# A change to a kernel

A Trainium2 kernel in Tile. Each change is traced through the code before it is run; then its result is given, and at the end why.

## The inputs

From the reference program:

~~~python
D_MODEL = 1024
BATCH = 1
SEQ = 512
DEPTH = 1
DEC_BATCH = 1
DEC_SEQ = 1024
PAST_LEN = 128
A_HEADS = 8
A_DK = 128
A_DV = D_MODEL // A_HEADS
A_WK = A_HEADS * A_DK
A_WV = A_HEADS * A_DV
R_HEADS = 8
R_DK = 64
R_DV = 2 * R_DK
R_WK = R_HEADS * R_DK
R_WV = R_HEADS * R_DV
CHUNK = 64
ROPE_BASE = 10000.0
LN_EPS = 1e-5
LOG_FLOOR = 1e-30
NEG_BIG = -1e30
DEEPNORM_ALPHA = (2.0 * DEPTH) ** 0.25
DEEPNORM_BETA = (8.0 * DEPTH) ** -0.25
IN_SEGMENTS = [A_WK, A_WK, A_WK, A_WV, A_WV, R_WK, R_WK, R_WV, R_WV]
VALUE_SEGMENTS = (3, 7)
IN_WIDTH = sum(IN_SEGMENTS)
IN_OFFSETS = [int(v) for v in np.cumsum(IN_SEGMENTS)[:-1]]
kernel_name = 'hybrid_hgrn2_retention_encoder'
F32 = jnp.float32
_first_inputs = setup_inputs
_narrow_inputs = setup_inputs
~~~

The reference program's inputs, by name, type and shape:

~~~text
x_prompt: float32 [1, 512, 1024]
x_sample: float32 [1, 1024, 1024]
c_prompt: float32 [1, 1024]
c_sample: float32 [1, 1024]
w_ada: float32 [1, 1024, 3072]
b_ada: float32 [1, 3072]
w_in: float32 [1, 1024, 8192]
hgrn_lb: float32 [1, 1024]
a_norm_w: float32 [1, 128]
ret_decay: float32 [1, 2, 8]
w_pa: float32 [1, 1024, 1024]
w_pb: float32 [1, 1024, 1024]
w_mg: float32 [1, 1024, 2048]
b_mg: float32 [1, 2048]
w_out: float32 [1, 1024, 1024]
ln_g: float32 [1, 1024]
ln_b: float32 [1, 1024]
~~~

## The kernel

This version passes the check below. Parts that the changes do not touch are left out, as marked.

~~~python
from contextlib import ExitStack
import concourse.bass as bass
import concourse.tile as tile
from concourse import mybir
from concourse._compat import with_exitstack
F32 = mybir.dt.float32
F32R = mybir.dt.float32r
I32 = mybir.dt.int32
AF = mybir.ActivationFunctionType
ALU = mybir.AluOpType
D = 1024
NK = 8
EPS = 1e-5
ALPHA = 2.0 ** 0.25
LEVELS = (1, 2, 4, 8, 16, 32, 64)
def col(ap, n):
    return ap.to_broadcast(n)
class Stream:
    def __init__(self, nc, raw_pool, w_pool, ring, raw_bufs, load):
        self.nc, self.raw_pool, self.w_pool = nc, raw_pool, w_pool
        self.ring, self.raw_bufs, self.load = ring, raw_bufs, load
        self.todo = []
        self.n_load = self.n_split = self.n_got = 0
        self.used = 0
        self.raws = {}
        self.tiles = {}
        self.live = {}
    def add(self, kind, *pieces):
        self.todo.append((kind, pieces))
    def start(self):
        self.flat = [(j, i) for j, (kind, ps) in enumerate(self.todo) for i in range(len(ps))]
        self.pump()
    def pump_loads(self):
        while self.n_load < len(self.flat) and len(self.raws) < self.raw_bufs:
            j, i = self.flat[self.n_load]
            t = self.raw_pool.tile([128, NK, 128], F32, name="raw", tag="raw", bufs=self.raw_bufs)
            self.load(t, self.todo[j][1][i])
            self.raws[j, i] = t
            self.n_load += 1
# ... lines 40 to 46 stand in the diff
        else:
            h = self.w_pool.tile([128, NK, 256], F32R, name="wh", tag="w", bufs=self.ring)
            l = self.w_pool.tile([128, NK, 256], F32R, name="wl", tag="w", bufs=self.ring)
            parts = [(h[:, :, 128 * i:128 * i + 128], l[:, :, 128 * i:128 * i + 128]) for i in range(2)]
            self.tiles[j] = (h, l)
# ... lines 52 to 57 stand in the diff
    def pump(self, limit=99):
        self.pump_loads()
# ... lines 60 to 66 stand in the diff
            self.used += need
            self.n_split += 1
            limit -= 1
    def take(self):
        j = self.n_split
        assert self.todo[j][0] == "x"
        self.n_split += 1
        return self.raws.pop((j, 0))
    def get(self):
        while self.todo[self.n_got][0] == "x":
            self.n_got += 1
        j = self.n_got
        assert j < self.n_split, (j, self.todo[j])
# ... lines 80 to 86 stand in the diff
        self.fn, self.w, self.need = fn, w, need
def interleave(filler, total, stages, marks):
    left = total
    weight = sum(s.w for s in stages)
    i = 0
    credit = 0.0
    for cost in filler:
        left -= cost
# ... lines 95 to 108 left out
        assert stages[i].need is None or stages[i].need in marks
# ... lines 110 to 112 left out
def layer(ctx, tc, x_p, x_s, c_p, c_s, w_ada, b_ada, w_in, hgrn_lb, a_norm_w, ret_decay, w_pa, w_pb, w_mg, b_mg,
          w_out, ln_g, ln_b, ident_d, mask_d, rope_d, dist_d, pos_d, out_p, out_s):
    nc = tc.nc
    V, S, G, T = nc.vector, nc.scalar, nc.gpsimd, nc.tensor
    cp = ctx.enter_context(tc.tile_pool(name="const", bufs=1))
    at = ctx.enter_context(tc.tile_pool(name="at", bufs=2))
    wp = ctx.enter_context(tc.tile_pool(name="wp", bufs=4))
    rp = ctx.enter_context(tc.tile_pool(name="rp", bufs=2))
    up = ctx.enter_context(tc.tile_pool(name="up", bufs=4))
    dp = ctx.enter_context(tc.tile_pool(name="scr", bufs=1, space=bass.MemoryType.DRAM))
    pg = ctx.enter_context(tc.tile_pool(name="pg", bufs=3, space=bass.MemoryType.PSUM))
    pl = ctx.enter_context(tc.tile_pool(name="pl", bufs=2, space=bass.MemoryType.PSUM))
# ... lines 125 to 131 stand in the diff
        return pool.tile(shape, F32, name=name, tag="b", bufs=bufs)
    gbank = lambda shape: bank(pg, shape, "g", 3)
    lbank = lambda shape: bank(pl, shape, "l", 2)
    tbank = lambda shape: bank(pt, shape, "t", 2)
    obank = lambda shape: bank(po, shape, "o", 1)
    ident = cp.tile([128, 128], F32, name="ident")
    mask = cp.tile([128, 5, 32], I32, name="mask")
    rope = cp.tile([128, 8, 2, 64], F32, name="rope")
    vec = cp.tile([128, 65], F32, name="vec")
    csil = cp.tile([128, 16], F32, name="csil")
    sc1 = cp.tile([128, 2, 8], F32, name="sc1")
    shf = cp.tile([128, 2, 8], F32, name="shf")
    gate = cp.tile([128, 2, 8], F32, name="gate")
    oml = cp.tile([128, 8], F32, name="oml")
    lbm = cp.tile([128, 8], F32, name="lbm")
    qsc = cp.tile([128, 8], F32, name="qsc")
    nhalf = cp.tile([128, 8], F32, name="nhalf")
    kd = cp.tile([128, 8, 2], F32, name="kd")
    cd = cp.tile([128, 8], F32, name="cd")
    pos = cp.tile([128, 2], F32, name="pos")
    lgt = cp.tile([128, 24], F32, name="lgt")
# ... lines 153 to 165 stand in the diff
    class Unit:
        pass
    def mk_unit(kind, g, i):
        u = Unit()
        u.kind, u.g, u.i = kind, g, i
        if g == 0:
            u.lanes = [(2 * i, 0), (2 * i + 1, 0)]
            u.seqs = [[(0, c) for c in range(4)], [(1, c) for c in range(4)]]
# ... lines 174 to 179 left out
    groups = [
# ... lines 181 to 183 left out
    def order_pre(u):
        if u.kind == "A":
            for ls in u.wl:
                h = u.lanes[ls[0]][0]
                for seg in range(3):
                    ws.add("f", (w_in, 1024 * seg + 128 * h))
        else:
            for ls in u.wl:
                r = u.lanes[ls[0]][0]
                ws.add("t", (w_in, 5120 + 128 * r), (w_in, 5632 + 128 * r))
    def order_mid(u):
        if u.kind == "A":
            for ls in u.wl:
                h = u.lanes[ls[0]][0]
                ws.add("t", (w_in, 3072 + 128 * h), (w_in, 4096 + 128 * h))
        else:
            for base in (6144, 7168):
# ... lines 201 to 209 stand in the diff
                order_pre(us[i + 1])
# ... lines 211 to 225 stand in the diff
        n = 0
        for k in range(NK):
            for wi, ai in ((0, 1), (1, 0), (0, 0)):
                T.matmul(ps, w[wi][:, k, :], a[ai](k), start=n == 0, stop=n == 3 * NK - 1)
                n += 1
                if n % 6 == 0 and n < 3 * NK:
                    yield 6 * 0.216
        yield 6 * 0.216
    def gemm_t(ps, w, a, t0):
# ... lines 235 to 246 left out
    def init_lane(u, l):
        h = u.lanes[l][0]
        X = u.X[l]
        u.T[l] = {}
        T1 = u.T[l][1] = sb("T1", [128, 2, 512])
        for d, x in ((0, 2), (1, 1)):
            V.tensor_scalar(out=T1[:, d, :], in0=X[:, x, :], scalar1=oml[:, h:h + 1], scalar2=lbm[:, h:h + 1],
                            op0=ALU.mult, op1=ALU.add)
        ks = u.ks[l] = sb("KM", [128, 512])
# ... lines 256 to 286 stand in the diff
            j, w = ws.get()
            for l in ls:
                u.Vt[l] = sb("V", [128, 4, 128])
                u.Gt[l] = sb("G", [128, 4, 128])
                b = u.lanes[l][1]
                for c in range(0, 4, 2):
                    ps = gbank([128, 2, 256])
                    for e in range(2):
                        yield from gemm_t(ps[:, e, :], w, u_t(u.g, b), 128 * (c + e))
                    S.activation(out=u.Vt[l][:, c:c + 2, :], in_=ps[:, :, 0:128], func=AF.Copy)
                    t = sb("sg", [128, 2, 128])
# ... lines 298 to 303 left out
    def mix(u, l, h):
        KM = u.KM[l] = sb("KM", [128, 512])
        K4 = halves(KM, h)
        S.activation(out=K4[:, :, 0, :], in_=halves(u.X[l][:, 0, :], h)[:, :, 0, :], func=AF.Copy)
        S.activation(out=K4[:, :, 1, :], in_=halves(u.X[l][:, 3, :], h)[:, :, 1, :], func=AF.Copy)
    def update(u, l, h):
        X, Th = u.X[l], u.T[l][h]
        P = 512 // (2 * h)
# ... lines 312 to 316 left out
        T2 = u.T[l][2 * h] = sb(f"T{2 * h}", [128, 2, P])
        G.tensor_tensor(out=T2, in0=Tv[:, :, :, 0], in1=Tv[:, :, :, 1], op=ALU.mult)
# ... lines 319 to 321 left out
    def lv_small(u, l, h):
        def fn():
# ... lines 324 to 332 left out
                u.Dt[l] = sb("D", [128, 4, 32])
# ... lines 334 to 343 left out
                A = u.At[l] = sb("A", [128, 4, 128])
# ... lines 345 to 349 left out
        def fn():
            ps = lbank([128, 4, 128])
            X, A = u.X[l], u.At[l]
            quads = []
            for b0 in range(0, 128, 2 * h):
                quads += [(b0, b0 + h, 0, 2), (b0 + h, b0, 3, 1)]
            for c in range(4):
                for s0, t0, kx, qx in quads:
                    T.matmul(ps[s0:s0 + h, c, t0:t0 + h], X[:, kx, 128 * c + s0:128 * c + s0 + h],
                             X[:, qx, 128 * c + t0:128 * c + t0 + h], start=True, stop=True, tile_position=(0, s0))
            for s0, t0, _, _ in quads:
                S.activation(out=A[s0:s0 + h, :, t0:t0 + h], in_=ps[s0:s0 + h, :, t0:t0 + h], func=AF.Copy)
            update(u, l, h)
# ... lines 363 to 370 left out
    def stages_A(u):
        st = []
# ... lines 373 to 379 left out
            def fn():
                ps = tbank([128, 4, 128])
                m = 0
                for (_, f, _, b, _) in pairs[n]:
                    for x, (l, c) in ((0, f), (3, b)):
                        T.transpose(ps[:, m, :], u.X[l][:, x, 128 * c:128 * c + 128], ident)
                        m += 1
                kt = kts[n] = sb("Kt", [128, 4, 128])
                S.activation(out=kt[:, 0:m, :], in_=ps[:, 0:m, :], func=AF.Copy)
            return fn
        def kvs(n):
            def fn():
                if n == 0:
                    for l in range(2):
                        u.St[l] = sb("S", [128, 2, 4, 128])
                kt = kts.pop(n)
                ps = tbank([128, 4, 128])
                m = 0
                for (_, f, _, b, _) in pairs[n]:
                    for l, c in (f, b):
                        T.matmul(ps[:, m, :], kt[:, m, :], u.Vt[l][:, c, :], start=True, stop=True)
                        m += 1
                m = 0
                for (i, f, f2, b, b2) in pairs[n]:
                    for d, (l, c), (l2, c2) in ((0, f, f2), (1, b, b2)):
                        dst = u.St[l2][:, d, c2, :]
                        if i == 0:
                            V.tensor_copy(out=dst, in_=ps[:, m, :])
                        else:
                            V.scalar_tensor_tensor(out=dst, in0=u.St[l][:, d, c, :],
                                                   scalar=u.T[l][128][:, d, c:c + 1], in1=ps[:, m, :],
                                                   op0=ALU.mult, op1=ALU.add)
                        m += 1
# ... lines 413 to 420 left out
        def o_lane(l):
            def fn():
# ... lines 423 to 433 left out
                junk = sb("sg", [128, 4, 128])
                ss = sb("D", [128, 8])
# ... lines 436 to 439 left out
                G.tensor_tensor(out=ss[:, 4:8], in0=ss[:, 0:4], in1=nhalf[:, 0:4], op=ALU.pow)
                y = ys[l] = sb("y", [128, 4, 128])
                for c in range(4):
                    V.scalar_tensor_tensor(out=y[:, c, :], in0=ps[:, c, :], scalar=ss[:, 4 + c:5 + c],
                                           in1=u.Gt[l][:, c, :], op0=ALU.mult, op1=ALU.mult)
            return fn
        def yt_lane(l):
            def fn():
                y = ys.pop(l)
# ... lines 449 to 458 stand in the diff
    def pre_R(u):
        u.X, u.Vt, u.Gt, u.St, u.C = {}, {}, {}, {}, {}
        for ls in u.wl:
            j, w = ws.get()
            for l in ls:
                b = u.lanes[l][1]
                X = u.X[l] = sb("X", [128, 4, 384])
# ... lines 466 to 471 left out
                        t = sb("sg", [128, 2, 256])
# ... lines 473 to 488 left out
        for part in range(2):
# ... lines 490 to 494 left out
                        u.Vt[l] = sb("T1", [128, 4, 256])
# ... lines 496 to 502 left out
                            t = sb("sg", [128, 2, 256])
                            S.activation(out=t, in_=ps, func=AF.Sigmoid)
                            gt = u.Gt[l, c // 2] = sb("T2" if l == 0 else "G", [128, 2, 256])
# ... lines 506 to 516 left out
            u.C[l] = sb("KM", [128, 2, 2, 128])
            nc.sync.dma_start(u.C[l], retc[2 * r:2 * r + 2].rearrange("h p a t -> p h a t"))
    def stages_R(u):
        st = [Stage(lambda: load_C(u), w=0.1)]
# ... lines 521 to 523 left out
            def fn():
                (i, f, _, b, _) = steps[n]
                kt = kds[n] = sb("Kt", [128, 2, 2, 64])
                for d, (l, c) in ((0, f), (1, b)):
                    r = u.lanes[l][0]
                    G.tensor_tensor(out=kt[:, :, d, :],
                                    in0=u.X[l][:, c, 256:384].rearrange("p (a b) -> p a b", a=2),
                                    in1=kd[:, 2 * r:2 * r + 2, d:d + 1].to_broadcast([128, 2, 64]), op=ALU.mult)
            return fn
        def kv(n):
            def fn():
                if n == 0:
                    for l in range(2):
                        u.St[l] = sb("S", [128, 4, 2, 128])
# ... lines 538 to 550 left out
                for d, (l, c), (l2, c2) in ((0, f, f2), (1, b, b2)):
                    r = u.lanes[l][0]
                    P = slice(64 * d, 64 * d + 64)
# ... lines 554 to 567 left out
            def fn():
                qk = []
                for e in range(2):
                    c = 2 * p + e
                    ps = tbank([128, 3, 128])
                    for i in range(3):
                        T.transpose(ps[:, i, :], u.X[l][:, c, 128 * i:128 * i + 128], ident)
                    t = sb("q", [128, 3, 128])
                    S.activation(out=t, in_=ps, func=AF.Copy)
                    qk.append(t)
                hold["qk", l, p] = qk
                qd = hold["qd", l, p] = sb("V", [128, 2, 2, 128])
                for e in range(2):
                    G.tensor_tensor(out=qd[:, e], in0=qk[e][:, 0:2, :], in1=u.C[l][:, :, 1, :], op=ALU.mult)
            return fn
        def am(l, p):
            def fn():
                qk = hold.pop(("qk", l, p))
                At = hold["A", l, p] = sb("A", [128, 2, 2, 128])
                for h in range(2):
                    ps = lbank([128, 2, 128])
                    P = slice(64 * h, 64 * h + 64)
                    for e in range(2):
                        T.matmul(ps[:, e, :], qk[e][P, 2, :], qk[e][P, h, :], start=True, stop=True,
                                 tile_position=(64 * h, 0))
                    V.tensor_tensor(out=At[:, :, h, :], in0=ps,
                                    in1=u.C[l][:, h, 0:1, :].to_broadcast([128, 2, 128]), op=ALU.mult)
            return fn
        def oo(l, p):
            def fn():
                At, qd = hold.pop(("A", l, p)), hold.pop(("qd", l, p))
                gt = u.Gt[l, p]
# ... lines 600 to 606 left out
                ss = sb("D", [128, 4, 16])
# ... lines 608 to 617 left out
                for i in range(4):
                    S.activation(out=y[:, i // 2, i % 2, :], in_=ps[:, i // 2, i % 2, :], func=AF.Identity,
                                 scale=ss[:, i, 9:10], bias=ss[:, i, 11:12])
                G.tensor_tensor(out=y, in0=y, in1=gt.rearrange("p a (b c) -> p a b c", b=2), op=ALU.mult)
            return fn
        def yt(l, p):
            def fn():
                y = hold.pop(("y", l, p))
                ps = tbank([128, 2, 2, 128])
# ... lines 627 to 637 stand in the diff
        seq = {}
        for i, (l, p) in enumerate(cps):
            seq.setdefault(2 * i, []).append(Stage(tq(l, p)))
            seq.setdefault(2 * i + 1, []).append(Stage(am(l, p)))
            seq.setdefault(2 * i + 3, []).append(Stage(oo(l, p), need=(u, "g", l, p)))
            seq.setdefault(2 * i + 6, []).append(Stage(yt(l, p)))
        for i in sorted(seq):
            st += seq[i][::-1]
        return st
    def gates(g):
# ... lines 648 to 693 stand in the diff
            nc.sync.dma_start(hs[i], xs[g][t0:t0 + 128, :])
        gt = [sb("V", [128, 512], name="gt") for _ in range(2)]
        lg = [sb("G", [128, 512], name="lg") for _ in range(2)]
        lb = [sb("KM", [128, 512], name="lb") for _ in range(2)]
        gflat = gated[8 * g:8 * g + 8].rearrange("a b -> (a b)").rearrange("(o n) -> o n", o=1)
        for i in range(2):
            c = slice(512 * i, 512 * i + 512)
            nc.sync.dma_start(gt[i], gflat[:, c].to_broadcast([128, 512]))
# ... lines 702 to 738 stand in the diff
    def new_u(g):
# ... lines 740 to 766 stand in the diff
        nc.sync.dma_start(rows[8:16, :], c_s.rearrange("o (k p) -> (o k) p", p=128))
        nc.sync.dma_start(rows[16:40, :], b_ada.rearrange("o (k p) -> (o k) p", p=128))
        nc.sync.dma_start(rows[40:48, :], hgrn_lb.rearrange("o (k p) -> (o k) p", p=128))
# ... lines 770 to 787 stand in the diff
        tmp = sb("G", [128, 3, 8], name="tmp")
        lb8 = vec[:, 40:48]
        V.tensor_tensor(out=tmp[:, 0], in0=lb8, in1=lb8, op=ALU.subtract)
        S.activation(out=tmp[:, 0], in_=tmp[:, 0], func=AF.Exp)
        V.reciprocal(out=tmp[:, 1], in_=tmp[:, 0])
        V.tensor_tensor(out=tmp[:, 0], in0=tmp[:, 0], in1=tmp[:, 1], op=ALU.mult)
        V.tensor_tensor(out=tmp[:, 2], in0=tmp[:, 0], in1=tmp[:, 0], op=ALU.subtract)
# ... lines 795 to 800 stand in the diff
        S.activation(out=e[:, 1], in_=e[:, 0], func=AF.Exp)
        V.tensor_scalar(out=e[:, 2], in0=e[:, 1], scalar1=2.0, scalar2=None, op0=ALU.add)
        V.reciprocal(out=e[:, 2], in_=e[:, 2])
        V.tensor_tensor(out=e[:, 1], in0=e[:, 1], in1=e[:, 2], op=ALU.mult)
        V.tensor_tensor(out=e[:, 2], in0=e[:, 1], in1=e[:, 1], op=ALU.mult)
        V.memset(e[:, 3], 2.0 / 19)
        for n in (17, 15, 13, 11, 9, 7, 5, 3, 1):
            V.tensor_tensor(out=e[:, 3], in0=e[:, 3], in1=e[:, 2], op=ALU.mult)
            V.tensor_scalar(out=e[:, 3], in0=e[:, 3], scalar1=2.0 / n, scalar2=None, op0=ALU.add)
        V.tensor_tensor(out=e[:, 3], in0=e[:, 3], in1=e[:, 1], op=ALU.mult)
        V.tensor_scalar(out=e[:, 4], in0=lgt, scalar1=0.0, scalar2=None, op0=ALU.min)
        V.tensor_tensor(out=lgt, in0=e[:, 4], in1=e[:, 3], op=ALU.subtract)
        for d in range(2):
            S.activation(out=kd[:, :, d], in_=lgt[:, 8 * d:8 * d + 8], func=AF.Exp, scale=pos[:, d:d + 1])
        S.activation(out=cd, in_=lgt[:, 16:24], func=AF.Exp, scale=128.0)
        for h in range(8):
            t = sb("sg", [128, 4, 128])
            c = sb("A", [128, 2, 128], name="rc")
            for d in range(2):
                S.activation(out=t[:, d], in_=dist[:, d], func=AF.Exp, scale=lgt[:, 8 * d + h:8 * d + h + 1])
            S.activation(out=t[:, 2], in_=posq, func=AF.Exp, scale=lgt[:, 16 + h:17 + h])
            for d in range(2):
                G.tensor_tensor(out=t[:, d], in0=t[:, d], in1=dist[:, 2 + d], op=ALU.mult)
# ... lines 824 to 854 stand in the diff
        return mid_A(u) if u.kind == "A" else mid_R(u)
    def chain(*gens):
        for g_ in gens:
            yield from g_
    PRE = {"A": 31.1, "R": 20.9}
    MID = {"A": 20.9, "R": 41.9}
    def run(gen):
        for _ in gen:
# ... lines 863 to 873 stand in the diff
                    nx = us[i + 1]
# ... lines 875 to 890 stand in the diff
    import numpy as np
    ident = np.eye(128, dtype=np.float32)
    s, t = np.arange(32)[:, None], np.arange(32)[None, :]
    mask = np.stack([(s // (2 * h) == t // (2 * h)) & (s // h != t // h) for h in LEVELS[:5]], 1)
    mask = np.tile(mask.astype(np.int32), (4, 1, 1))
    inv = (10000.0 ** (-np.arange(0, 64, 2, dtype=np.float64) / 64)).astype(np.float32)
    ang = (np.arange(1024, dtype=np.float32)[:, None] * inv[None, :]).astype(np.float64)
    cos, sin = np.cos(ang).astype(np.float32), np.sin(ang).astype(np.float32)
    rope = np.stack([np.concatenate([cos, cos], 1), np.concatenate([-sin, sin], 1)], 1)
    s, t = np.arange(128)[:, None], np.arange(128)[None, :]
    dist = np.stack([np.maximum(t - s, 0), np.maximum(s - t, 0), (t >= s) * 0.125, (s >= t) * 0.125])
    posq = np.concatenate([np.tile(t + 1, (64, 1)), np.tile(128 - t, (64, 1))], 0)
    pos = np.concatenate([posq, 127 - s, s], 1)
    f = np.float32
    return {"ident": ident, "mask": mask, "rope": rope.astype(f), "dist": dist.astype(f), "pos": pos.astype(f)}
def kernel(**inputs):
# ... lines 907 to 911 left out
    def give(name, a):
        arrays[name] = a
        args.append(nc.dram_tensor(name, a.shape, mybir.dt.from_np(a.dtype), kind="ExternalInput").ap())
# ... lines 915 to 922 left out
    for i, s in enumerate(shapes):
        args.append(nc.dram_tensor(f"out_{i}", s[1:], F32, kind="ExternalOutput").ap())
# ... lines 925 to 928 left out
~~~

## The check

Each version is built for the chip and then run in the instruction-level simulator with its race detector on. The run must end, and the outputs must be finite and agree with the reference within bounds. A version can fail by a data race, a semaphore race, a deadlock, NaN or inf, wrong values, a read of memory that it has not written, or a refusal by the build. The simulator fills memory that was never written with NaN and refuses most reads of bytes that still belong to an earlier tile. Tile gives a tile its slot at its first write; tiles of one tag take their slots in the order in which the code first writes them, while other ready work may be reordered; a deadlock over slots is found when the kernel is built.

## Change 1, to the kernel above

~~~diff
--- before.py
+++ after.py
@@ -40,7 +40,11 @@
     def split(self, j):
         nc = self.nc
         kind, ps = self.todo[j]
-        if kind == "f":
+        if kind == "k":
+            w = self.w_pool.tile([128, 2, 768], F32R, name="wk", tag="w", bufs=self.ring)
+            parts = [(w[:, 0], w[:, 1])]
+            self.tiles[j] = (w[:, 0], w[:, 1])
+        elif kind == "f":
             w = self.w_pool.tile([128, 2, NK, 128], F32R, name="w", tag="w", bufs=self.ring)
             parts = [(w[:, 0], w[:, 1])]
             self.tiles[j] = (w[:, 0], w[:, 1])
@@ -52,6 +56,8 @@
         for i, (hi, lo) in enumerate(parts):
             self.pump_loads()
             raw = self.raws.pop((j, i))
+            if kind == "k":
+                raw = raw.rearrange("p k n -> p (k n)")[:, 0:768]
             nc.scalar.activation(out=hi, in_=raw, func=AF.Copy)
             nc.vector.tensor_tensor(out=lo, in0=raw, in1=hi.bitcast(F32), op=ALU.subtract)
             self.pump_loads()
@@ -60,7 +66,7 @@
         while self.n_split < len(self.todo) and limit > 0:
             if self.todo[self.n_split][0] == "x":
                 break
-            need = 1 if self.todo[self.n_split][0] == "f" else 2
+            need = 2 if self.todo[self.n_split][0] == "t" else 1
             if self.used + need > self.ring:
                 break
             self.split(self.n_split)
@@ -80,7 +86,7 @@
         self.n_got += 1
         return j, self.tiles.pop(j)
     def done(self, j):
-        self.used -= 1 if self.todo[j][0] == "f" else 2
+        self.used -= 2 if self.todo[j][0] == "t" else 1
         self.pump()
 class Stage:
     def __init__(self, fn, w=1.0, need=None):
@@ -125,7 +131,7 @@
     pt = ctx.enter_context(tc.tile_pool(name="pt", bufs=2, space=bass.MemoryType.PSUM))
     po = ctx.enter_context(tc.tile_pool(name="po", bufs=1, space=bass.MemoryType.PSUM))
     BUFS = {"X": 4, "T1": 2, "T2": 2, "T4": 2, "T8": 2, "T16": 2, "T32": 2, "T64": 2, "T128": 2, "KM": 2, "q": 2,
-            "D": 2, "A": 2, "V": 3, "G": 3, "sg": 2, "Kt": 2, "S": 2, "y": 2, "yT": 1}
+            "D": 2, "A": 2, "V": 3, "G": 3, "sg": 2, "Kt": 2, "S": 2, "y": 2, "yT": 2}
     def sb(tag, shape, dt=F32, name=None):
         return at.tile(shape, dt, name=name or tag, tag=tag, bufs=BUFS[tag])
     def bank(pool, shape, name, bufs):
@@ -153,13 +159,14 @@
     retc = dp.tile([8, 128, 2, 128], F32, name="retc")
     gated = dp.tile([16, 128], F32, name="gated")
     NT = (512, 1024)
-    yd = [dp.tile([16, 128, NT[g]], F32, name=f"yd{g}") for g in range(2)]
+    yd = [dp.tile([2, 2, 128, 8, NT[g]], F32R, name=f"yd{g}") for g in range(2)]
     gd = [dp.tile([16, 128, NT[g]], F32, name=f"gd{g}") for g in range(2)]
     xs, outs = (x_p, x_s), (out_p, out_s)
     def load_w(t, piece):
         src, c0 = piece
-        if src is x_s:
-            nc.sync.dma_start(t.rearrange("p k n -> p (k n)"), src[c0:c0 + 128, :])
+        if src is None:
+            nc.sync.dma_start(t.rearrange("p k n -> p (k n)")[:, 0:768].rearrange("p (s c) -> p s c", s=3),
+                              w_in[c0:c0 + 128, 0:3072].rearrange("p (s c) -> p s c", s=3)[:, :, 0:256])
             return
         nc.sync.dma_start(t, src[:, c0:c0 + 128].rearrange("(k p) n -> p k n", p=128))
     ws = Stream(nc, rp, wp, 4, 2, load_w)
@@ -201,9 +208,19 @@
                 for ls in u.wl:
                     r = u.lanes[ls[0]][0]
                     ws.add("t", (w_in, base + 256 * r), (w_in, base + 256 * r + 128))
+    LEAD = 4
+    p_order = [(0, n) for n in range(LEAD)]
+    for n in range(8):
+        p_order.append((1, n))
+        if n + LEAD < 8:
+            p_order.append((0, n + LEAD))
     for g in range(2):
         us = groups[g]
-        order_pre(us[0])
+        if g == 0:
+            for k in range(NK):
+                ws.add("k", (None, 128 * k))
+        else:
+            order_pre(us[0])
         for i, u in enumerate(us):
             order_mid(u)
             if i + 1 < len(us):
@@ -211,15 +228,13 @@
         for b in range(NT[g] // 512):
             for n in range(16):
                 ws.add("f", (w_mg, 128 * n))
+                if g == 0 and n < 8:
+                    ws.add("x", (w_ada, 2048 + 128 * n))
         for b in range(NT[g] // 512):
-            for n in range(8):
-                ws.add("f", (w_pa, 128 * n))
-                ws.add("f", (w_pb, 128 * n))
+            for part, n in p_order:
+                ws.add("f", ((w_pa, w_pb)[part], 128 * n))
             for n in range(4):
                 ws.add("t", (w_out, 256 * n), (w_out, 256 * n + 128))
-                if g == 0 and n > 0:
-                    for i in ((), (0, 1), (2, 3), (4, 5, 6, 7))[n]:
-                        ws.add("x", (x_s, 128 * i))
     marks = set()
     uh = {}
     def gemm_f(ps, w, a):
@@ -256,31 +271,33 @@
         G.tensor_tensor(out=ks, in0=X[:, 0, :], in1=X[:, 3, :], op=ALU.add)
         for d, x in ((0, 2), (1, 1)):
             V.tensor_tensor(out=X[:, x, :], in0=T1[:, d, :], in1=u.q[l], op=ALU.mult)
+    def evac(u, l, seg, ps):
+        h = u.lanes[l][0]
+        if seg == 0:
+            u.X[l] = sb("X", [128, 4, 512])
+            t = sb("sg", [128, 512])
+            S.activation(out=t, in_=ps, func=AF.Sigmoid)
+            u.q[l] = sb("q", [128, 512])
+            V.scalar_tensor_tensor(out=u.q[l], in0=ps, scalar=qsc[:, h:h + 1], in1=t, op0=ALU.mult, op1=ALU.mult)
+        else:
+            ip, im = ((2, 0), (1, 3))[seg - 1]
+            S.activation(out=u.X[l][:, ip, :], in_=ps, func=AF.Sigmoid)
+            S.activation(out=u.X[l][:, im, :], in_=ps, func=AF.Sigmoid, scale=-1.0)
+            if seg == 2:
+                init_lane(u, l)
+    def prep_A(u):
+        u.X, u.q, u.T, u.ks, u.KM, u.Dt, u.At = [{} for _ in range(7)]
+        u.Vt, u.Gt, u.St = {}, {}, {}
     def pre_A(u):
         g = u.g
-        u.X, u.q, u.T, u.ks, u.KM, u.Dt, u.At, u.lv = [{} for _ in range(8)]
-        u.Vt, u.Gt, u.St = {}, {}, {}
+        prep_A(u)
         for ls in u.wl:
-            h = u.lanes[ls[0]][0]
             for seg in range(3):
                 j, w = ws.get()
                 for l in ls:
-                    if seg == 0:
-                        u.X[l] = sb("X", [128, 4, 512])
                     ps = gbank([128, 512])
                     yield from gemm_f(ps, w, u_f(g, u.lanes[l][1]))
-                    if seg == 0:
-                        t = sb("sg", [128, 512])
-                        S.activation(out=t, in_=ps, func=AF.Sigmoid)
-                        u.q[l] = sb("q", [128, 512])
-                        V.scalar_tensor_tensor(out=u.q[l], in0=ps, scalar=qsc[:, h:h + 1], in1=t, op0=ALU.mult,
-                                               op1=ALU.mult)
-                    else:
-                        ip, im = ((2, 0), (1, 3))[seg - 1]
-                        S.activation(out=u.X[l][:, ip, :], in_=ps, func=AF.Sigmoid)
-                        S.activation(out=u.X[l][:, im, :], in_=ps, func=AF.Sigmoid, scale=-1.0)
-                        if seg == 2:
-                            init_lane(u, l)
+                    evac(u, l, seg, ps)
                 ws.done(j)
     def mid_A(u):
         for wi, ls in enumerate(u.wl):
@@ -449,10 +466,15 @@
                 ps = tbank([128, 4, 128])
                 for c in range(4):
                     T.transpose(ps[:, c, :], y[:, c, :], ident)
-                yt = sb("yT", [128, 4, 128])
-                S.activation(out=yt, in_=ps, func=AF.Copy, scale=vec[:, 64:65])
+                pf = ps.rearrange("p c t -> p (c t)")
                 h, b = u.lanes[l]
-                S.dma_start(yd[u.g][h, :, 512 * b:512 * b + 512], yt.rearrange("p c t -> p (c t)"))
+                hi = sb("yT", [128, 512], F32R)
+                lo = sb("yT", [128, 512], F32R)
+                S.activation(out=hi, in_=pf, func=AF.Copy, scale=vec[:, 64:65])
+                V.scalar_tensor_tensor(out=lo, in0=pf, scalar=vec[:, 64:65], in1=hi.bitcast(F32), op0=ALU.mult,
+                                       op1=ALU.subtract)
+                for i, a in ((0, hi), (1, lo)):
+                    nc.gpsimd.dma_start(yd[u.g][0, i, :, h, 512 * b:512 * b + 512].bitcast(F32), a.bitcast(F32))
             return fn
         st += [Stage(o_lane(0)), Stage(o_lane(1)), Stage(yt_lane(0)), Stage(yt_lane(1))]
         return st
@@ -627,11 +649,15 @@
                 for e in range(2):
                     for h in range(2):
                         T.transpose(ps[:, h, e, :], y[:, e, h, :], ident)
-                yT = sb("yT", [128, 2, 256])
-                S.activation(out=yT, in_=ps.rearrange("p h e t -> p h (e t)"), func=AF.Copy)
+                pf = ps.rearrange("p h e t -> p h (e t)")
                 r, b = u.lanes[l]
                 t0 = 512 * b + 256 * p
-                S.dma_start(yd[u.g][8 + 2 * r:10 + 2 * r, :, t0:t0 + 256].rearrange("h p t -> p h t"), yT)
+                hi = sb("yT", [128, 2, 256], F32R)
+                lo = sb("yT", [128, 2, 256], F32R)
+                S.activation(out=hi, in_=pf, func=AF.Copy)
+                V.tensor_tensor(out=lo, in0=pf, in1=hi.bitcast(F32), op=ALU.subtract)
+                for i, a in ((0, hi), (1, lo)):
+                    nc.gpsimd.dma_start(yd[u.g][1, i, :, 2 * r:2 * r + 2, t0:t0 + 256].bitcast(F32), a.bitcast(F32))
             return fn
         cps = [(l, p) for l in range(2) for p in range(2)]
         n = len(cps)
@@ -648,46 +674,60 @@
         for b in range(NT[g] // 512):
             for n in range(16):
                 j, w = ws.get()
+                if g == 0 and n < 8:
+                    ada_cols(gbank([128, 4]), ws.take(), gate[:, :, n], 16 + n, 1.0)
+                    ws.pump()
+                if n == 8 and (g == 0 or b == 1):
+                    load_y(g, 0, 0)
                 ps = gbank([128, 512])
                 yield from gemm_f(ps, w, u_f(g, b))
                 t = sb("sg", [128, 512])
                 S.activation(out=t, in_=ps, func=AF.Sigmoid, bias=vec[:, 48 + n:49 + n])
                 S.dma_start(gd[g][n, :, 512 * b:512 * b + 512], t)
                 ws.done(j)
+        if g == 0:
+            ps = gbank([128, 128])
+            T.transpose(ps[0:16, :], gate.rearrange("p a b -> p (a b)"), ident)
+            t = sb("sg", [128, 128], name="gT")
+            V.tensor_copy(out=t[0:16, :], in_=ps[0:16, :])
+            S.dma_start(gated, t[0:16, :])
     yb = {}
     def load_y(g, b, part):
-        hi = up.tile([128, 8, 512], F32R, name="yh", tag="u", bufs=4)
-        lo = up.tile([128, 8, 512], F32R, name="yl", tag="u", bufs=4)
-        yb[part] = (hi, lo)
-        for k in range(8):
-            t = sb("Kt", [128, 512])
-            nc.sync.dma_start(t, yd[g][8 * part + k, :, 512 * b:512 * b + 512])
-            S.activation(out=hi[:, k, :], in_=t, func=AF.Copy)
-            V.tensor_tensor(out=lo[:, k, :], in0=t, in1=hi[:, k, :].bitcast(F32), op=ALU.subtract)
+        yb[part] = []
+        for i in range(2):
+            t = up.tile([128, 8, 512], F32R, name="y2", tag="u", bufs=4)
+            nc.sync.dma_start(t.bitcast(F32), yd[g][part, i, :, :, 512 * b:512 * b + 512].bitcast(F32))
+            yb[part].append(t)
     def pblock(g, b, st):
         st["s"] = {}
-        for n in range(8):
-            if n % 4 == 0:
-                st["s"][n // 4] = (sb("X", [128, 4, 512], F32R, name="sh"), sb("X", [128, 4, 512], F32R, name="sl"))
-            ga = sb("y", [128, 512], name="ga")
-            nc.sync.dma_start(ga, gd[g][n, :, 512 * b:512 * b + 512])
-            gr = sb("q", [128, 512], name="gr")
-            nc.sync.dma_start(gr, gd[g][8 + n, :, 512 * b:512 * b + 512])
-            ts_ = []
-            for part, gt in ((0, ga), (1, gr)):
-                j, w = ws.get()
-                ps = gbank([128, 512])
-                yield from gemm_f(ps, w, [lambda k, p=p, part=part: yb[part][p][:, k, :] for p in range(2)])
+        gt = {}
+        def load_g(i):
+            if i < len(p_order):
+                part, n = p_order[i]
+                gt[i] = sb(("y", "q")[part], [128, 512], name="gt")
+                nc.sync.dma_start(gt[i], gd[g][8 * part + n, :, 512 * b:512 * b + 512])
+        load_g(0)
+        ta = {}
+        for i, (part, n) in enumerate(p_order):
+            load_g(i + 1)
+            j, w = ws.get()
+            ps = gbank([128, 512])
+            yield from gemm_f(ps, w, [lambda k, p=p, part=part: yb[part][p][:, k, :] for p in range(2)])
+            if part == 0:
+                t = ta[n] = sb(("Kt", "T2")[n % 2], [128, 512], name="ta")
+            else:
                 t = sb("sg", [128, 512])
-                V.tensor_tensor(out=t, in0=ps, in1=gt, op=ALU.mult)
-                ts_.append(t)
-                ws.done(j)
-            s = sb("A", [128, 512], name="s")
-            G.tensor_tensor(out=s, in0=ts_[0], in1=ts_[1], op=ALU.add)
-            hi, lo = st["s"][n // 4]
-            S.activation(out=hi[:, n % 4, :], in_=s, func=AF.Copy)
-            V.tensor_tensor(out=lo[:, n % 4, :], in0=s, in1=hi[:, n % 4, :].bitcast(F32), op=ALU.subtract)
-    def oblock(g, b, st):
+            V.tensor_tensor(out=t, in0=ps, in1=gt.pop(i), op=ALU.mult)
+            ws.done(j)
+            if part == 1:
+                if n % 4 == 0:
+                    st["s"][n // 4] = (sb("X", [128, 4, 512], F32R, name="sh"), sb("X", [128, 4, 512], F32R, name="sl"))
+                s = sb("A", [128, 512], name="s")
+                G.tensor_tensor(out=s, in0=ta.pop(n), in1=t, op=ALU.add)
+                hi, lo = st["s"][n // 4]
+                S.activation(out=hi[:, n % 4, :], in_=s, func=AF.Copy)
+                V.tensor_tensor(out=lo[:, n % 4, :], in0=s, in1=hi[:, n % 4, :].bitcast(F32), op=ALU.subtract)
+    def oblock(g, b, st, last):
         hs = [sb("T1" if i < 2 else "S", [128, 1024], name="h") for i in range(4)]
         for i in range(4):
             t0 = 512 * b + 128 * i
@@ -702,37 +742,44 @@
             nc.sync.dma_start(lg[i], ln_g[:, c].to_broadcast([128, 512]))
             nc.sync.dma_start(lb[i], ln_b[:, c].to_broadcast([128, 512]))
         ap_s = [lambda k, t0, p=p: st["s"][k // 4][p][:, k % 4, t0:t0 + 128] for p in range(2)]
+        stat = cp.tile([128, 4, 28], F32, name="stat", tag="stat")
+        def finish(i):
+            def fn():
+                h, ss = hs[i], stat[:, i]
+                V.bn_aggr(ss[:, 24:26], ss[:, 0:24].rearrange("p (a b) -> p a b", a=4))
+                G.tensor_scalar(out=ss[:, 26:27], in0=ss[:, 25:26], scalar1=EPS, scalar2=None, op0=ALU.add)
+                G.tensor_tensor(out=ss[:, 27:28], in0=ss[:, 26:27], in1=nhalf[:, 0:1], op=ALU.pow)
+                for q in range(2):
+                    hq = h[:, 512 * q:512 * q + 512]
+                    V.scalar_tensor_tensor(out=hq, in0=hq, scalar=ss[:, 24:25], in1=lg[q], op0=ALU.subtract,
+                                           op1=ALU.mult)
+                t0 = 512 * b + 128 * i
+                for q in range(2):
+                    hq = h[:, 512 * q:512 * q + 512]
+                    V.scalar_tensor_tensor(out=hq, in0=hq, scalar=ss[:, 27:28], in1=lb[q], op0=ALU.mult, op1=ALU.add)
+                    nc.gpsimd.dma_start(outs[g][t0:t0 + 128, 512 * q:512 * q + 512], hq)
+            return fn
+        def epi(n, i, ps):
+            m = ps.shape[1]
+            t = sb("sg", [128, m, 256])
+            gg = gt[n // 2][:, 256 * (n % 2):256 * (n % 2) + 256].rearrange("p (o c) -> p o c", o=1)
+            V.tensor_tensor(out=t, in0=ps, in1=gg.to_broadcast([128, m, 256]), op=ALU.mult)
+            for e in range(m):
+                h = hs[i + e][:, 256 * n:256 * n + 256]
+                V.scalar_tensor_tensor(out=h, in0=h, scalar=ALPHA, in1=t[:, e, :], op0=ALU.mult, op1=ALU.add)
+                V.bn_stats(stat[:, i + e, 6 * n:6 * n + 6], h)
         for n in range(4):
             j, w = ws.get()
-            for i in range(0, 4, 2):
-                ps = gbank([128, 2, 256])
-                for e in range(2):
+            step = 1 if last and n == 3 else 2
+            for i in range(0, 4, step):
+                ps = gbank([128, step, 256])
+                for e in range(step):
                     yield from gemm_t(ps[:, e, :], w, ap_s, 128 * (i + e))
-                t = sb("sg", [128, 2, 256])
-                gg = gt[n // 2][:, 256 * (n % 2):256 * (n % 2) + 256].rearrange("p (o c) -> p o c", o=1)
-                V.tensor_tensor(out=t, in0=ps, in1=gg.to_broadcast([128, 2, 256]), op=ALU.mult)
-                for e in range(2):
-                    h = hs[i + e][:, 256 * n:256 * n + 256]
-                    V.scalar_tensor_tensor(out=h, in0=h, scalar=ALPHA, in1=t[:, e, :], op0=ALU.mult, op1=ALU.add)
-                if n == 3:
-                    for e in range(2):
-                        h = hs[i + e]
-                        ss = sb("D", [128, 32])
-                        for q in range(2):
-                            V.bn_stats(ss[:, 6 * q:6 * q + 6], h[:, 512 * q:512 * q + 512])
-                        V.bn_aggr(ss[:, 12:14], ss[:, 0:12].rearrange("p (a b) -> p a b", a=2))
-                        G.tensor_scalar(out=ss[:, 14:15], in0=ss[:, 13:14], scalar1=EPS, scalar2=None, op0=ALU.add)
-                        G.tensor_tensor(out=ss[:, 15:16], in0=ss[:, 14:15], in1=nhalf[:, 0:1], op=ALU.pow)
-                        G.tensor_tensor(out=ss[:, 16:17], in0=ss[:, 12:13], in1=ss[:, 15:16], op=ALU.mult)
-                        G.tensor_scalar(out=ss[:, 17:18], in0=ss[:, 16:17], scalar1=-1.0, scalar2=None, op0=ALU.mult)
-                        S.activation(out=h, in_=h, func=AF.Identity, scale=ss[:, 15:16], bias=ss[:, 17:18])
-                        for q in range(2):
-                            hq = h[:, 512 * q:512 * q + 512]
-                            V.tensor_tensor(out=hq, in0=hq, in1=lg[q], op=ALU.mult)
-                            G.tensor_tensor(out=hq, in0=hq, in1=lb[q], op=ALU.add)
-                        t0 = 512 * b + 128 * (i + e)
-                        S.dma_start(outs[g][t0:t0 + 128, :], h)
+                epi(n, i, ps)
+                if step == 1:
+                    finish(i)()
             ws.done(j)
+        st["finish"] = [] if last else [Stage(finish(i)) for i in range(4)]
     def split_u(g, b, t32, dst):
         S.activation(out=dst(uh[g, b, 0]), in_=t32, func=AF.Copy)
         V.tensor_tensor(out=dst(uh[g, b, 1]), in0=t32, in1=dst(uh[g, b, 0]).bitcast(F32), op=ALU.subtract)
@@ -740,27 +787,39 @@
         for b in range(NT[g] // 512):
             for p in range(2):
                 uh[g, b, p] = up.tile([128, 8, 512], F32R, name="u", tag="u", bufs=4)
-    def u_stage(g, b, i):
+    xt = {}
+    def load_x(i):
+        if i < 8:
+            for q, tag in ((0, "Kt"), (1, "T2")):
+                xt[i, q] = sb(tag, [128, 512], name="xt")
+                nc.sync.dma_start(xt[i, q], x_s[128 * i:128 * i + 128, 512 * q:512 * q + 512])
+    def u_stage(i):
         def fn():
-            xt = ws.take().rearrange("p k n -> p (k n)")
-            for k0 in (0, 4):
+            if i == 0:
+                load_x(0)
+            load_x(i + 1)
+            b, t0 = i // 4, 128 * (i % 4)
+            for q in range(2):
+                k0 = 4 * q
+                x = xt.pop((i, q))
                 ps = tbank([128, 4, 128])
                 for k in range(4):
-                    T.transpose(ps[:, k, :], xt[:, 128 * (k0 + k):128 * (k0 + k) + 128], ident)
-                t32 = sb("yT" if k0 else "y", [128, 4, 128])
+                    T.transpose(ps[:, k, :], x[:, 128 * k:128 * k + 128], ident)
+                t32 = sb("y", [128, 4, 128])
                 for k in range(4):
-                    V.tensor_scalar(out=t32[:, k, :], in0=ps[:, k, :], scalar1=sc1[:, g, k0 + k:k0 + k + 1],
-                                    scalar2=shf[:, g, k0 + k:k0 + k + 1], op0=ALU.mult, op1=ALU.add)
-                split_u(g, b, t32, lambda a: a[:, k0:k0 + 4, 128 * i:128 * i + 128])
-            ws.pump()
+                    sc, sh = sc1[:, 1, k0 + k:k0 + k + 1], shf[:, 1, k0 + k:k0 + k + 1]
+                    if k < 2:
+                        V.tensor_scalar(out=t32[:, k, :], in0=ps[:, k, :], scalar1=sc, scalar2=sh, op0=ALU.mult,
+                                        op1=ALU.add)
+                    else:
+                        S.activation(out=t32[:, k, :], in_=ps[:, k, :], func=AF.Identity, scale=sc, bias=sh)
+                split_u(1, b, t32, lambda a: a[:, k0:k0 + 4, t0:t0 + 128])
         return fn
-    def ada_block(dst, j, add):
-        t = sb("X", [128, 8, 128], name="wa")
-        nc.sync.dma_start(t, w_ada[:, 128 * j:128 * j + 128].rearrange("(k p) n -> p k n", p=128))
-        ps = obank([128, 2])
+    def ada_cols(ps, t, dst, j, add):
         for k in range(8):
-            T.matmul(ps, t[:, k, :], csil.rearrange("p (g k) -> p g k", g=2)[:, :, k], start=k == 0, stop=k == 7)
-        V.tensor_scalar(out=dst, in0=ps, scalar1=vec[:, 16 + j:17 + j], scalar2=add, op0=ALU.add, op1=ALU.add)
+            T.matmul(ps[:, 0:2], t[:, k, :], csil.rearrange("p (g k) -> p g k", g=2)[:, :, k], start=k == 0,
+                     stop=k == 7)
+        V.tensor_scalar(out=dst, in0=ps[:, 0:2], scalar1=vec[:, 16 + j:17 + j], scalar2=add, op0=ALU.add, op1=ALU.add)
     def startup():
         rows = sb("KM", [128, 128], name="rows")
         nc.sync.dma_start(rows[0:8, :], c_p.rearrange("o (k p) -> (o k) p", p=128))
@@ -770,18 +829,20 @@
         nc.sync.dma_start(rows[48:64, :], b_mg.rearrange("o (k p) -> (o k) p", p=128))
         nc.sync.dma_start(rows[64:65, :], a_norm_w)
         nc.sync.dma_start(ident, ident_d)
-        nc.scalar.dma_start(mask, mask_d)
-        nc.scalar.dma_start(rope, rope_d.rearrange("(t p) a c -> p t a c", p=128))
-        nc.scalar.dma_start(pos, pos_d[:, 128:130])
-        dist = sb("G", [128, 5, 128], name="dist") if False else cp.tile([128, 4, 128], F32, name="dist")
-        posq = sb("G", [128, 128], name="posq")
-        nc.scalar.dma_start(dist, dist_d.rearrange("a p t -> p a t"))
-        nc.scalar.dma_start(posq, pos_d[:, 0:128])
-        rdb = ret_decay.rearrange("l d h -> l (d h)")
-        nc.scalar.dma_start(lgt[:, 0:16], rdb.to_broadcast([128, 16]))
-        nc.scalar.dma_start(lgt[0:64, 16:24], rdb[:, 0:8].to_broadcast([64, 8]))
-        nc.scalar.dma_start(lgt[64:128, 16:24], rdb[:, 8:16].to_broadcast([64, 8]))
         G.memset(nhalf, -0.5)
+        wa, xk = {}, {}
+        def loads(k):
+            if k < NK:
+                wa[k] = sb("X", [128, 2, 8, 128], name="wa")
+                for i, c0 in ((0, 1024), (1, 0)):
+                    nc.sync.dma_start(wa[k][:, i], w_ada[:, c0 + 128 * k:c0 + 128 * k + 128].rearrange(
+                        "(k p) n -> p k n", p=128))
+                xk[k] = sb("V", [128, 4, 128], name="xk")
+                nc.sync.dma_start(xk[k], x_p[:, 128 * k:128 * k + 128].rearrange("(t p) c -> p t c", p=128))
+        loads(0)
+        ws.start()
+        loads(1)
+        loads(2)
         ps = tbank([128, 128])
         T.transpose(ps[:, 0:65], rows[0:65, :], ident[0:65, 0:65])
         V.tensor_copy(out=vec, in_=ps[:, 0:65])
@@ -795,6 +856,57 @@
         V.tensor_scalar(out=oml, in0=tmp[:, 2], scalar1=-1.0, scalar2=1.0, op0=ALU.mult, op1=ALU.add)
         V.tensor_scalar(out=lbm, in0=tmp[:, 2], scalar1=1e-30, scalar2=None, op0=ALU.max)
         V.tensor_scalar(out=qsc, in0=oml, scalar1=128.0 ** -0.5, scalar2=None, op0=ALU.mult)
+        sg = sb("D", [128, 16], name="csg")
+        S.activation(out=sg, in_=vec[:, 0:16], func=AF.Sigmoid)
+        V.tensor_tensor(out=csil, in0=vec[:, 0:16], in1=sg, op=ALU.mult)
+        u0 = groups[0][0]
+        prep_A(u0)
+        new_u(0)
+        acc = {}
+        for l, mk in ((0, gbank), (1, lbank)):
+            for seg in range(3):
+                acc[l, seg] = (obank if (l, seg) == (1, 2) else mk)([128, 512])
+        def products(k):
+            j, w = ws.get()
+            for l in range(2):
+                for seg in range(3):
+                    n0 = 256 * seg + 128 * l
+                    for n, (wi, ai) in enumerate(((0, 1), (1, 0), (0, 0))):
+                        T.matmul(acc[l, seg], w[wi][:, n0:n0 + 128], uh[0, 0, ai][:, k, :],
+                                 start=k == 0 and n == 0, stop=k == 7 and n == 2)
+            ws.done(j)
+        for k in range(NK):
+            t = wa.pop(k)
+            ps = tbank([128, 2, 2])
+            ada_cols(ps[:, 0], t[:, 0], sc1[:, :, k], 8 + k, 1.0)
+            ada_cols(ps[:, 1], t[:, 1], shf[:, :, k], k, 0.0)
+            ps = tbank([128, 4, 128])
+            x = xk.pop(k)
+            for i in range(4):
+                T.transpose(ps[:, i, :], x[:, i, :], ident)
+            t32 = sb("y", [128, 512], name="t32")
+            V.tensor_scalar(out=t32, in0=ps.rearrange("p a b -> p (a b)"), scalar1=sc1[:, 0, k:k + 1],
+                            scalar2=shf[:, 0, k:k + 1], op0=ALU.mult, op1=ALU.add)
+            split_u(0, 0, t32, lambda a: a[:, k, :])
+            loads(k + 3)
+            if k:
+                products(k - 1)
+        products(NK - 1)
+        for l in range(2):
+            for seg in range(3):
+                evac(u0, l, seg, acc.pop((l, seg)))
+    def retention_consts():
+        nc.scalar.dma_start(mask, mask_d)
+        nc.scalar.dma_start(rope, rope_d.rearrange("(t p) a c -> p t a c", p=128))
+        nc.scalar.dma_start(pos, pos_d[:, 128:130])
+        dist = sb("S", [128, 4, 128], name="dist")
+        posq = sb("S", [128, 128], name="posq")
+        nc.scalar.dma_start(dist, dist_d.rearrange("a p t -> p a t"))
+        nc.scalar.dma_start(posq, pos_d[:, 0:128])
+        rdb = ret_decay.rearrange("l d h -> l (d h)")
+        nc.scalar.dma_start(lgt[:, 0:16], rdb.to_broadcast([128, 16]))
+        nc.scalar.dma_start(lgt[0:64, 16:24], rdb[:, 0:8].to_broadcast([64, 8]))
+        nc.scalar.dma_start(lgt[64:128, 16:24], rdb[:, 8:16].to_broadcast([64, 8]))
         e = sb("D", [128, 5, 24], name="e")
         V.tensor_scalar(out=e[:, 0], in0=lgt, scalar1=-1.0, scalar2=None, op0=ALU.mult)
         V.tensor_tensor(out=e[:, 0], in0=e[:, 0], in1=lgt, op=ALU.min)
@@ -824,31 +936,6 @@
             G.tensor_tensor(out=c[:, 0], in0=t[:, 0], in1=t[:, 1], op=ALU.add)
             G.tensor_scalar(out=c[:, 1], in0=t[:, 2], scalar1=0.125, scalar2=None, op0=ALU.mult)
             nc.gpsimd.dma_start(retc[h], c)
-        sg = sb("D", [128, 16], name="csg")
-        S.activation(out=sg, in_=vec[:, 0:16], func=AF.Sigmoid)
-        V.tensor_tensor(out=csil, in0=vec[:, 0:16], in1=sg, op=ALU.mult)
-        xt = [sb("T1" if i < 2 else "S", [128, 1024], name="xt") for i in range(4)]
-        for i in range(4):
-            nc.sync.dma_start(xt[i], xs[0][128 * i:128 * i + 128, :])
-        new_u(0)
-        for k in range(8):
-            ada_block(sc1[:, :, k], 8 + k, 1.0)
-            ada_block(shf[:, :, k], k, 0.0)
-            ps = tbank([128, 4, 128])
-            for i in range(4):
-                T.transpose(ps[:, i, :], xt[i][:, 128 * k:128 * k + 128], ident)
-            t32 = sb("y", [128, 512], name="t32")
-            V.tensor_scalar(out=t32, in0=ps.rearrange("p a b -> p (a b)"), scalar1=sc1[:, 0, k:k + 1],
-                            scalar2=shf[:, 0, k:k + 1], op0=ALU.mult, op1=ALU.add)
-            split_u(0, 0, t32, lambda a: a[:, k, :])
-    def gate_stage():
-        for k in range(8):
-            ada_block(gate[:, :, k], 16 + k, 1.0)
-        ps = tbank([128, 128])
-        T.transpose(ps[0:16, :], gate.rearrange("p a b -> p (a b)"), ident)
-        t = sb("D", [128, 128], name="gT")
-        V.tensor_copy(out=t[0:16, :], in_=ps[0:16, :])
-        S.dma_start(gated, t[0:16, :])
     def pre(u):
         return pre_A(u) if u.kind == "A" else pre_R(u)
     def mid(u):
@@ -863,11 +950,12 @@
             pass
     with tc.manual_schedule():
         startup()
-        ws.start()
-        gate_stage()
+        retention_consts()
+        more = []
         for g in range(2):
             us = groups[g]
-            run(pre(us[0]))
+            if g:
+                interleave(pre(us[0]), 12.0, more, marks)
             for i, u in enumerate(us):
                 st = stages_A(u) if u.kind == "A" else stages_R(u)
                 if i + 1 < len(us):
@@ -875,16 +963,22 @@
                     interleave(chain(mid(u), pre(nx)), MID[u.kind] + PRE[nx.kind], st, marks)
                 else:
                     interleave(chain(mid(u), gates(g)), MID[u.kind] + 60.0, st, marks)
-            for b in range(NT[g] // 512):
+            more = []
+            nb = NT[g] // 512
+            for b in range(nb):
                 st = {}
-                load_y(g, b, 0)
-                load_y(g, b, 1)
-                run(pblock(g, b, st))
+                if b == 0:
+                    load_y(g, 0, 1)
+                interleave(pblock(g, b, st), 83.0, more, marks)
                 stages = []
                 if g == 0:
                     new_u(1)
-                    stages = [Stage(u_stage(1, i // 4, i % 4), w=0.6 if i < 4 else 1.0) for i in range(8)]
-                interleave(oblock(g, b, st), 42.0, stages, marks)
+                    stages = [Stage(u_stage(i)) for i in range(8)]
+                elif b == 0:
+                    load_y(g, 1, 0)
+                    load_y(g, 1, 1)
+                interleave(oblock(g, b, st, g == 1 and b == nb - 1), 42.0, stages, marks)
+                more = st["finish"]
 _INS = ["x_prompt", "x_sample", "c_prompt", "c_sample", "w_ada", "b_ada", "w_in", "hgrn_lb", "a_norm_w", "ret_decay",
         "w_pa", "w_pb", "w_mg", "b_mg", "w_out", "ln_g", "ln_b"]
 def _constants():
~~~

### Trace

1. Hunks in order.
- `split`/`pump`/`done`: new kind "k", tag "w", tile [128,2,768], ring cost 1.
- BUFS: "yT" 1 to 2.
- `yd`: [2,2,128,8,NT] F32R in DRAM. `load_w`: a None source loads three 256-column strips.
- Orders: eight "k" items replace `order_pre(us[0])` for g=0. "x" items follow `w_mg` 0..7. `p_order` sets the w_pa/w_pb order.
- `evac`, `prep_A`: factored out of `pre_A`.
- Both yt stages: write hi and lo, stored by gpsimd.
- `gates`: the gate columns and `load_y` move in. `pblock`: tags Kt/T2 hold `ta`.
- `oblock`: `stat` in `cp`, `finish` deferred. `u_stage`: x in tags Kt/T2.
- `startup`: tags X and V, six accumulators. `retention_consts`: dist and posq in tag S. The main loop passes `more`.

2. Does SBUF still fit? Tags in bytes: X 32768, T1 8192, T2..T128 8128, KM 4096, q 4096, D 1024, A 4096, V 6144, G 6144, sg 4096, Kt 4096, S 8192, y 4096, yT 4096, sum 99264. wp 32768, rp 8192, up 65536 bring it to 205760. The constants with 32-byte padding: ident 512, mask 640, rope 4096, vec 288, csil/sc1/shf/gate 256, nhalf/oml/lbm/qsc 128, kd 64, cd 32, pos 32, lgt 96, stat 448 = 6592. Total 212352. The Trainium skill's SBUF page gives 224 KiB less 16 KiB, about 208 KiB, leaving about 500. The old total was 211904: yT adds 2048, stat adds 448, and dist leaving `cp` returns 2048. It fits narrowly.

3. "k" stream. Raw is written in columns 0..767 and read through `[:, 0:768]`; no unwritten byte is read. `ws.start()` splits k0..k3 (used 4), and loads k4 and k5 wait for the raw slots of k2 and k3, split earlier in order. `products(k)` gets one, then `done` subtracts 1 and pumps. Need and release both use the test for "t", so they balance. Column 256*seg+128*l is w_in column 1024*seg+128*l, heads 0 and 1, which are the lanes of `mk_unit(...,0,0)`.

4. Startup slots. X has 4: wa0, wa1, wa2 live, wa3 loaded after k=0 is consumed. V has 3: xk0..2, then xk3 is loaded after the transposes of xk0. At k=7, `loads(10)` does nothing. `csil`, `oml`, `lbm` and `qsc` are computed before their uses, and `G.memset(nhalf` stays.

5. PSUM. acc takes 3 g, 2 l and 1 o banks; the loop uses only the 2 t banks, so 8 in all. Each acc has its own bank, with start at k=0,n=0 and stop at k=7,n=2. In the ada bank two groups share 2 KiB: the second `start` clears the bits of the first. Does that lose a sum? The first group has made all 8 matmuls before the second begins, and clearing leaves data intact, so its value stands. All accs are evacuated before a later g, l or o tile.

6. Do the evacuations match? l0 runs seg 0,1,2 then init, l1 likewise: q 2, T1 2 and KM 2 (rows is already consumed). Only `u.lv` disappears; its possible readers are in omitted lines and no printed line reads it.

7. `retention_consts`: dist and posq take both S slots and are read up to h=7, before `kvs(0)` writes S. mask, rope, kd, cd and retc are first read by stages or `pre_R` afterwards. The `e` and `lgt` chain moves with its loads.

8. "x" items in gates. n=0: w_mg0 is split and the pump stops at x0, while the raws hold x0 and w_mg1. `get` returns w_mg0, `take` finds x0, `ws.pump()` after the ada matmuls splits w_mg1 and stops at x1. A middle trip n=4 repeats this; `get` skips the x. At n=7 x7 is taken and the pump runs on to w_mg8. The assertion holds each time. The gate transpose follows all 8 columns, and `gated` is written before `oblock` reads it.

9. yd layout. A stores [0,i,:,h,tokens], [128,512]; R stores [1,i,:,2r:2r+2,256], matching [128,2,256]. `load_y` reads [128,8,512], so k equals h or 2r+h, the old rows. lo is ps*vec-hi with one PSUM input, which is legal. Does the DMA cast? Both sides are bitcast to F32, so none occurs, and the bits were rounded when hi and lo were written. Tile orders sync reads after gpsimd writes of the DRAM tile.

10. Is part 0 loaded before it is complete? In gates at n=8 this needs every A unit finished. The group order is left out; if R is last, as `MID`/marks suggest, the A stores are already emitted. No printed line contradicts it.

11. Slots of "u". g=0: uh takes 2, part 0 takes the other 2, part 1 reuses uh after gates. g=1: uh takes 4; part 0 at b=1,n=8 reuses uh[1,0], last read in gates b=0; part 1 follows gates. The loads for b=1 follow pblock(1,0) in order. No slot waits on later code.

12. `pblock`: order (0,0..3),(1,0),(0,4)...(1,3),(0,7),(1,4..7). Kt holds ta0 and ta2; ta4 is written after ta0 is popped and added. T2 does the same for odd n. Gate tags y and q hold at most two. The `ws` order is the same list, so the weights match.

13. Deferred `finish`: hs in T1/S, lb in KM, lg in G, stat with one slot. pblock uses X, y, q, Kt, T2, sg, A, all disjoint. Could `pre` of g=1 ask for T1 or KM while finish is still to come? A first init_lane there follows five gemms, 25.9, against the total of 12. The spacing lines are omitted, but old gates already ran beyond their total (83 against 60), so an overrun is handled. The next stat write comes after all four finishes.

14. Arithmetic: four bn_stats of 256 fill columns 0..23, aggregated as [4,6]; (h-mean)*g*rstd+b equals the old form. The last block with step 1 makes [128,1,256] and calls finish after its own stats.

15. `u_stage`: x(i) and x(i+1) fill Kt 2 and T2 2; x(i+1) reuses x(i-1), already transposed. sc and sh index group 1. ACT and VectorE read one PSUM bank, and Tile serialises that pair.

16. No fault is established. The riskiest new access is hs/lb surviving into the next `pre`; `interleave(pre(us[0]), 12.0, more, marks)` empties `more` before the first T1 request. Second are the about 500 spare bytes and the F32R tiles filled through a bitcast. A pass is the forecast.

Verdict before the run: it passes the check (chance of passing: 80 in 100).

### Result

The version passed the check.

## Why change 1 passed

A near version deadlocked:

~~~text
DeadlockException: Deadlock detected!
Tile raw_8608 (needed by I-8609, InstDMACopy from kernel.py::171) is waiting for a slot of tag 'raw' (without tag= or offset=, a tile's tag is its name) of pool 'rp' (bufs=2); all of that tag's slots are held by raw_8449, raw_8517.
Tile KM_8558 (needed by I-8559, InstTensorTensor from kernel.py::271) is waiting for a slot of tag 'KM' (without tag= or offset=, a tile's tag is its name) of pool 'at' (bufs=2); all of that tag's slots are held by lb_7664, lb_7665.
If the tiles on a line above must be live at the same time, raise bufs= for their tag or give some of them another tag.
  line 1019, in kernel: with tile.TileContext(nc) as tc:
~~~

From that version to this one:

~~~diff
--- before.py
+++ after.py
@@ -956,5 +956,5 @@
             us = groups[g]
             if g:
-                interleave(pre(us[0]), PRE["A"], more, marks)
+                interleave(pre(us[0]), 12.0, more, marks)
             for i, u in enumerate(us):
                 st = stages_A(u) if u.kind == "A" else stages_R(u)
~~~

The tightest place is the deferred `finish` of the g=0 output block. `lb` holds both slots of "KM" until `finish(3)` reads it, and `init_lane` of the next unit asks for "KM" with `ks = u.ks[l] = sb("KM", [128, 512])`. One gemm costs 24 × 0.216 = 5.184, and the first `init_lane` comes after five of them, at 25.92.

The line that holds is `interleave(pre(us[0]), 12.0, more, marks)`. Its budget runs out in the third gemm, so all four finishes are likely issued long before 25.92; the spacing lines of `interleave` are left out.

The near version differs only there: `PRE["A"]` is 31.1, six gemms, so the stages spread over the whole `pre` and at least the last finish came after `init_lane`. The message confirms it: KM_8558 waits while `lb_7664` and `lb_7665` hold both slots. No T1 wait is listed, although `init_lane` writes T1 first; likely finishes 0 and 1, the readers of the T1 tiles, were already out. The raw wait is likely a consequence: the splits that free those slots queue behind the blocked work. The rule comes from the message and the stated slot rule: a new tile needs a free slot of its tag, and its holder must not be freed only by later code that waits for the new tile or, as under `tc.manual_schedule()`, queues behind its first write.

On a chip. No chip run of this version is shown, and a pass in the simulator leaves that open.

The trace in hindsight. The forecast was right. Step 13 decided it: it asked whether `pre` could request T1 or KM before the finishes, and set 25.9 against 12.0. Recounted: 5 × 5.184 = 25.92; SBUF 212352 of about 212,800 bytes, about 500 spare; eight PSUM banks in startup. Step 16 names T1 as the limit; the near run shows KM as the tighter tag, since only `finish(3)` frees `lb`. Step 13 rested on the left-out spacing lines of `interleave`, and step 10 guessed that the R units come last. Step 6 relied on no left-out reader of `u.lv`. The pass settles these three for the simulator, and also the narrow SBUF fit and the bitcast-filled F32R tiles.

To carry over. When an epilogue is deferred into the next phase as interleaved stages, compare the cost at which the last stage is issued with the cost at which that phase first requests a tag the epilogue still holds.
